# A change to a kernel

A Trainium2 kernel in raw Bass for eight cores. Each change is traced through the code before it is run; then its result is given, and at the end why.

## The inputs

From the reference program:

~~~python
D_MODEL = 1024
BATCH = 1
SEQ = 2048
DEPTH = 1
N_MIXERS = 2
ATTN_HEADS = 16
ATTN_KV_HEADS = 2
ATTN_HEAD_DIM = 64
WINDOW = 128
BLOCK = 128
ATTN_QKV_WIDTH = (ATTN_HEADS + 2 * ATTN_KV_HEADS) * ATTN_HEAD_DIM
MLSTM_HEADS = 8
MLSTM_QK_DIM = 64
MLSTM_V_DIM = 128
CHUNK = 64
MLSTM_IN_WIDTH = MLSTM_HEADS * (2 * MLSTM_QK_DIM + 2 * MLSTM_V_DIM) + 2 * MLSTM_HEADS
D_FF = 2816
CONV_WIDTH = 3
PLE_DIM = 256
LN_EPS = 1e-5
ALPHA = (2.0 * DEPTH) ** 0.25
BETA = (8.0 * DEPTH) ** -0.25
kernel_name = "hybrid_swa_sink_mlstm_convffn_deepnorm"
N_ATTN_LAYERS = _n_layers_of(0)
N_MLSTM_LAYERS = _n_layers_of(1)
_drawn_inputs = setup_inputs
def setup_inputs(seed: int = 0) -> dict:
    key = jax.random.key(seed)
    ks = jax.random.split(key, 24)
    nrm = lambda k, shape: jax.random.normal(k, shape, jnp.float32)
    NA, NM = N_ATTN_LAYERS, N_MLSTM_LAYERS
    f_bias = jnp.broadcast_to(jnp.linspace(3.0, 6.0, MLSTM_HEADS, dtype=jnp.float32), (NM, MLSTM_HEADS))
    mlstm_b_gates = jnp.concatenate(
        [0.1 * nrm(ks[8], (NM, MLSTM_HEADS)), f_bias + 0.1 * nrm(ks[9], (NM, MLSTM_HEADS))], axis=-1)
    return {
        "x": nrm(ks[0], (BATCH, SEQ, D_MODEL)),
        "p": nrm(ks[1], (DEPTH, BATCH, SEQ, PLE_DIM)),
        "attn_w_qkv": nrm(ks[2], (NA, D_MODEL, ATTN_QKV_WIDTH)) * D_MODEL ** -0.5,
        "attn_b_qkv": 0.02 * nrm(ks[3], (NA, ATTN_QKV_WIDTH)),
        "attn_sinks": 0.5 * nrm(ks[4], (NA, ATTN_HEADS)),
        "attn_w_o": nrm(ks[5], (NA, ATTN_HEADS * ATTN_HEAD_DIM, D_MODEL)) * (ATTN_HEADS * ATTN_HEAD_DIM) ** -0.5 * BETA,
        "mlstm_w_in": nrm(ks[6], (NM, D_MODEL, MLSTM_IN_WIDTH)) * D_MODEL ** -0.5,
        "mlstm_b_gates": mlstm_b_gates,
        "mlstm_w_out": nrm(ks[7], (NM, MLSTM_HEADS * MLSTM_V_DIM, D_MODEL)) * (MLSTM_HEADS * MLSTM_V_DIM) ** -0.5 * BETA,
        "ln1_g": 1.0 + 0.02 * nrm(ks[10], (DEPTH, D_MODEL)),
        "ln1_b": 0.02 * nrm(ks[11], (DEPTH, D_MODEL)),
        "ffn_w_up": nrm(ks[12], (DEPTH, D_MODEL, 2 * D_FF)) * D_MODEL ** -0.5,
        "ffn_conv_w": nrm(ks[13], (DEPTH, CONV_WIDTH, 2 * D_FF)) * CONV_WIDTH ** -0.5,
        "ffn_conv_b": 0.02 * nrm(ks[14], (DEPTH, 2 * D_FF)),
        "ffn_w_down": nrm(ks[15], (DEPTH, D_FF, D_MODEL)) * D_FF ** -0.5 * BETA,
        "ple_w": nrm(ks[16], (DEPTH, PLE_DIM, D_MODEL)) * PLE_DIM ** -0.5,
        "ple_gate_w": nrm(ks[17], (DEPTH, D_MODEL, D_MODEL)) * D_MODEL ** -0.5,
        "ple_gate_b": 0.02 * nrm(ks[18], (DEPTH, D_MODEL)),
        "ln2_g": 1.0 + 0.02 * nrm(ks[19], (DEPTH, D_MODEL)),
        "ln2_b": 0.02 * nrm(ks[20], (DEPTH, D_MODEL)),
    }
def setup_inputs(seed=0):
    import zlib
    import numpy as np
    out = dict(_drawn_inputs(seed))
    spreads = {}
    factors = {'attn_b_qkv': 5.879,
     'attn_sinks': 5.822,
     'ln1_g': 2.987,
     'ln1_b': 2.894,
     'ffn_conv_b': 6.984,
     'ple_gate_b': 64.0,
     'ln2_g': 8.07,
     'ln2_b': 8.379}
    for name, (base, spread) in spreads.items():
        noise = np.random.default_rng([zlib.crc32(name.encode()), seed]).standard_normal(out[name].shape)
        drawn = base * np.exp(spread * noise) if base else spread * noise
        out[name] = __import__('jax').numpy.asarray(drawn.astype(out[name].dtype))
    for name, factor in factors.items():
        out[name] = (out[name] * factor).astype(out[name].dtype)
    return out
~~~

## The kernel

This version passes the check below. Parts that the changes do not touch are left out, as marked.

~~~python
from contextlib import ExitStack
import numpy as np
import concourse.bass as bass
from concourse import mybir
F32 = mybir.dt.float32
F32R = mybir.dt.float32r
ALU = mybir.AluOpType
ACT = mybir.ActivationFunctionType
P = 128
CORES = 8
SEQ, D = 2048, 1024
HEADS, KV, HD = 16, 2, 64
PAIRS = HEADS // KV
FF, PLE = 2816, 256
WINDOW, CONV = 128, 3
KT = D // P
NF = FF // P
HALF = 512
TOK = SEQ // CORES
TB = TOK // P
HALO = CONV - 1
NQ = HALO + TOK
NK = WINDOW + NQ
HK = HALO + P
HR = HALO * PAIRS
ALPHA = 2.0 ** 0.25
EPS = 1e-5
# ... lines 28 to 36 stand in the diff
EARLY = KT // 2 + 1
# ... lines 38 to 44 stand in the diff
RESIDUAL = [(half, b, part) for half in range(2) for b in range(2) for part in range(3)]
C_CONV = 0
# ... lines 47 to 50 left out
C_BV = C_BK + 1
C_END = C_BV + 1
# ... lines 53 to 73 stand in the diff
               "uu": lambda i: w_up[2 * i + 1], "d": lambda i: w_down[i]}
    with ExitStack() as ctx:
# ... lines 76 to 85 left out
        def new(name, shape, dt=F32):
            return nc.alloc_sbuf_tensor_at(name, shape, dt, offset=room(size(shape)))
        def share(*tensors):
            place = room(max(sum(size(s) for _, s, _ in ts) for ts in tensors))
            made = []
            for ts in tensors:
                o = place
                for name, shape, dt in ts:
                    made.append(nc.alloc_sbuf_tensor_at(name, shape, dt, offset=o))
                    o += size(shape)
            return made
        raw = [new(f"raw{i}", [P, 1024]) for i in range(RAW)]
        split = [[new(f"w{i}{part}", [P, 1024], F32R) for part in ("h", "l")] for i in range(SPLIT)]
        x_raw = new("x_raw", [P, KT, NK])
        xh, xl, x1h, x1l = share([("xh", [P, KT, NK], F32R), ("xl", [P, KT, NK], F32R)],
                                 [("x1h", [P, KT, NQ], F32R), ("x1l", [P, KT, NQ], F32R)])
        qh, ql, g2_b, b2_b, gelu0, gelu1, acth0, acth1, acth2, acth3, actl0, actl1, actl2, actl3, tap0, tap1 = share(
            [("qh", [P, PAIRS, NQ], F32R), ("ql", [P, PAIRS, NQ], F32R)],
# ... lines 104 to 110 stand in the diff
        xs, x1s, qs, os_ = (xh, xl), (x1h, x1l), (qh, ql), (oh, ol)
        acts = ((acth0, actl0), (acth1, actl1), (acth2, actl2), (acth3, actl3))
# ... lines 113 to 120 left out
        g1_b, b1_b, gate_bb = new("g1_b", [P, D]), new("b1_b", [P, D]), new("gate_bb", [P, D])
        cols, table = new("cols", [P, C_END]), new("table", [P, T_END])
        hal = new("hal", [P, H_END])
        ident, ones = new("ident", [P, P]), new("ones", [P, P])
# ... lines 125 to 127 left out
        rden, rden_b = new("rden", [P, 2, TB, KV]), new("rden_b", [P, 2, TB, KV, HD])
        rdenT = new("rdenT", [P, TOK])
# ... lines 130 to 135 stand in the diff
        hz, hsq = new("hz", [P, KT, HALO]), new("hsq", [P, KT, HALO])
        mhalf = new("mhalf", [P, HALO])
        stats, mv = new("stats", [P, TB, KT, 6]), new("mv", [P, TB, 2])
        rstd, shift = new("rstd", [P, TB, 1]), new("shift", [P, TB, 1])
        bank = [ctx.enter_context(nc.psum_tensor(f"bank{i}", [P, HALF], F32)) for i in range(8)]
        def sem(name):
            return ctx.enter_context(nc.semaphore(name))
# ... lines 143 to 149 left out
        rows1_in, rows2_in = sem("rows1_in"), sem("rows2_in")
        w_hi, w_lo_gp, w_lo_ve, w_used = sem("w_hi"), sem("w_lo_gp"), sem("w_lo_ve"), sem("w_used")
# ... lines 152 to 155 left out
        q_sum, q_hi, q_lo = sem("q_sum"), sem("q_hi"), sem("q_lo")
        qk_ps, logits_ok, exps_ok, rden_ok = sem("qk_ps"), sem("logits_ok"), sem("exps_ok"), sem("rden_ok")
        esink_ok, prob_turned, probT_ok = sem("esink_ok"), sem("prob_turned"), [sem("probT_ok0"), sem("probT_ok1")]
        rden_spread, h_read = sem("rden_spread"), sem("h_read")
        pv_ps, rden_turned, rdenT_ok, o_ok, o_hi, o_lo = (sem("pv_ps"), sem("rden_turned"), sem("rdenT_ok"), sem("o_ok"),
                                                          sem("o_hi"), sem("o_lo"))
        hq_zero, hq_ok = sem("hq_zero"), sem("hq_ok")
# ... lines 163 to 170 stand in the diff
        hz_ps, hz_mean, hz_sq, hz_sum, hz_hi, hz_lo = (sem("hz_ps"), sem("hz_mean"), sem("hz_sq"), sem("hz_sum"), sem("hz_hi"),
                                                        sem("hz_lo"))
        gate_ps, gate_sum, gate_sig, resid, rows1_ok = (sem("gate_ps"), sem("gate_sum"), sem("gate_sig"), sem("resid"),
                                                        sem("rows1_ok"))
        resid_in = sem("resid_in")
        tapg_ok, tapu_ok, convg_ok, gelu_ok = sem("tapg_ok"), sem("tapu_ok"), sem("convg_ok"), sem("gelu_ok")
# ... lines 177 to 191 stand in the diff
            return bank[f % 2 * 2 + (kind == "uu")]
        def added_by(f):
            return sum(part > 0 for _, _, part in RESIDUAL[:max(0, f - SUMS_FROM + 1)])
        def early_part(u, i):
            width = len(FIRST) * P if ORDER[u][0] == "e" else HALF
            return slice(i * width, (i + 1) * width)
        def used(kind, i):
            return w_used, UNIT[kind, i] + 1
        def low_done(u):
            return (w_lo_ve, lows_before(u + 1, True)) if low_on_vector(u) else (w_lo_gp, lows_before(u + 1, False))
        def blocks(w):
            return w[:, :].rearrange("p (k m) -> p k m", k=KT)
        def f32(ap):
            return ap.bitcast(F32)
        block = ctx.enter_context(nc.Block())
        @block.sync
        def _(sp):
            def load(u):
                kind, i = ORDER[u]
                if RAW <= u < RAW + EARLY:
                    sp.wait_ge(early_lo, 2 * (u - RAW + 1))
                elif u >= RAW:
                    sp.wait_ge(*low_done(u - RAW))
                sp.dma_start(raw[u % RAW][:, :], weights[kind](i)).then_inc(raw_in[u % RAW], 16)
            def load_early(u, first, end):
                kind, n = ORDER[u]
                s = slice(early_part(u, first).start, early_part(u, end - 1).stop)
                sp.dma_start(raw[u][:, s], weights[kind](n)[:, s]).then_inc(early_in[u][first], 16)
# ... lines 220 to 239 left out
            sp.dma_start(p_raw[:, :, :], pT_in[:, :, :]).then_inc(p_in, 16)
            load(EARLY + 2)
            sp.dma_start(cols[:, 0:C_G1], columns[:, 0:C_G1]).then_inc(conv_in, 16)
            for u in range(EARLY + 3, UNIT["o", 0]):
# ... lines 244 to 249 stand in the diff
            for row, to in ((ln2_g, g2_b), (ln2_b, b2_b)):
                sp.dma_start(to[:, :], row[0, :].partition_broadcast(P)).then_inc(rows2_in, 16)
            for u in range(UNIT["ug", 1], len(ORDER)):
                load(u)
            for i, (b, first, end) in enumerate(OUT_PARTS):
                sp.wait_ge(y_ve, i + 1)
                sp.dma_start(out[b, :, first:end], y[:, b, first:end]).then_inc(stored, 16)
            sp.wait_ge(stored, 16 * len(OUT_PARTS))
        @block.tensor
        def _(pe):
            def mm3(o, a, b, start, stop):
# ... lines 261 to 272 stand in the diff
            def first_units():
                outs = (bank[B_K][:, 0:NK], q_bank(0)[:, 0:NQ], bank[B_V][:, 0:NK])
# ... lines 275 to 286 left out
            def tokens(x, first, n):
                return [lambda k, i=i: x[i][:, k, first:first + n] for i in range(2)]
# ... lines 289 to 313 left out
            def turn_v():
# ... lines 315 to 318 left out
                pe.transpose(bank[B_VT][0:HALO, HALF - P:HALF], v_tmp[:, 0:HALO], ident[:, :]).then_inc(v_turned, 1)
# ... lines 320 to 325 stand in the diff
                        for h in range(KV):
# ... lines 327 to 329 left out
            def weigh_v(j):
# ... lines 331 to 338 stand in the diff
                    slots = slice(1, 3) if t == 1 else slice(t * 3 // 2, t * 3 // 2 + 1)
# ... lines 340 to 343 left out
            def turn_rden(j):
                pe.wait_ge(rden_spread, j + 1)
                for b in range(TB):
                    last = pe.transpose(bank[B_PV[j % 2]][:, TOK + b * P:TOK + (b + 1) * P],
                                        rden_b[:, j % 2, b].rearrange("p h d -> p (h d)"), ident[:, :])
# ... lines 349 to 355 stand in the diff
                                         hqs[a][h * HD:(h + 1) * HD, :],
# ... lines 357 to 359 left out
            def halo_turn_prob():
                pe.wait_ge(h_exp, 1)
                for h in range(KV):
                    pe.transpose(bank[B_H][:, h * HR:(h + 1) * HR], hprob[0:HR, h, HALO:HK], ident[0:HR, 0:HR])
                for h in range(KV):
                    last = pe.transpose(bank[B_H][0:HALO, (KV + h) * HR:(KV + h + 1) * HR], hprob[0:HR, h, 0:HALO],
                                        ident[0:HR, 0:HR])
                last.then_inc(h_turned, 1)
            def halo_weigh_v():
                pe.wait_ge(h_probT, 1)
                for h in range(KV):
                    s = slice(h * HD, (h + 1) * HD)
                    pe.matmul(bank[B_H][0:HR, TOK + h * HD:TOK + (h + 1) * HD], hprobT[:, h, :], v[:, 0, s], start=True, stop=False,
                              skip_group_check=True)
                    last = pe.matmul(bank[B_H][0:HR, TOK + h * HD:TOK + (h + 1) * HD], hprobT_first[0:HALO, h, :], v_first[0:HALO, s],
                                     start=False, stop=True, skip_group_check=True)
                last.then_inc(h_pv, 1)
            def halo_turn_o():
                pe.wait_ge(h_o, 1)
                pe.transpose(bank[B_H][:, 0:HR], ho[0:HR, :], ident[0:HR, 0:HR]).then_inc(h_oT, 1)
            def embed(i, b, k):
                u = UNIT["p", i]
# ... lines 382 to 389 stand in the diff
                if k == 1:
# ... lines 391 to 413 stand in the diff
            def turn_x1(k):
                if k == 1:
                    pe.wait_ge(ple_ok, 2 * TB - 1)
# ... lines 417 to 495 left out
            for j in range(PAIRS - 1):
# ... lines 497 to 505 left out
                if j >= 1:
# ... lines 507 to 531 stand in the diff
            turn_x1(0)
            turn_x1(1)
            for k in range(KT):
                gates(k)
# ... lines 536 to 542 stand in the diff
                    halo_mean(hsq[:, :, :])
# ... lines 544 to 551 left out
        def _(sc):
            def copy(o, i):
                return sc.activation(o, i, ACT.Copy)
            def high(kind, i):
                u = UNIT[kind, i]
                sc.wait_ge(raw_in[u % RAW], 16 * (u // RAW + (u % RAW >= EARLY)))
                if u >= SPLIT:
                    sc.wait_ge(w_used, u - SPLIT + 1)
                copy(split[u % SPLIT][0][:, :], raw[u % RAW][:, :]).then_inc(w_hi, 1)
# ... lines 561 to 583 left out
            def halo_exps():
                sc.wait_ge(h_max, 1)
                for h in range(KV):
                    sc.activation(hprob[0:HR, h, :], hprob[0:HR, h, :], ACT.Exp, scale=hal[0:HR, H_SLOPE + h:H_SLOPE + h + 1],
                                  bias=hbias[0:HR, h:h + 1], accum_out=hden[0:HR, h:h + 1])
                sc.activation(hesink[0:HR, :], hsmx[0:HR, :], ACT.Exp).then_inc(h_exp, 1)
            def prob_out(j):
                sc.wait_ge(prob_turned, j * TB + 1)
                if j >= 1:
                    sc.wait_ge(pv_ps, j)
# ... lines 594 to 600 stand in the diff
                else:
                    sc.wait_ge(*used("p", i))
                copy(ple[:, b, i * HALF:(i + 1) * HALF], bank[B_PLE[i][b]][:, :]).then_inc(ple_ok, 1)
# ... lines 604 to 624 left out
            for j in range(PAIRS):
# ... lines 626 to 631 left out
                exps(j)
# ... lines 633 to 647 stand in the diff
                if j == PAIRS - 2:
# ... lines 649 to 680 stand in the diff
                    sc.wait_ge(hz_sum, 1)
                    copy(x1h[:, :, 0:HALO], hz[:, :, :]).then_inc(hz_hi, 1)
# ... lines 683 to 720 left out
        def _(ve):
            def own():
                ve.drain()
            def low(kind, i):
                u = UNIT[kind, i]
                w = split[u % SPLIT]
                ve.wait_ge(w_hi, u + 1 - EARLY)
                ve.tensor_tensor(w[1][:, :], raw[u % RAW][:, :], f32(w[0][:, :]), ALU.subtract).then_inc(w_lo_ve, 1)
# ... lines 729 to 742 left out
            def logits(j):
                ve.wait_ge(qk_ps, j + 1)
                if j >= 1:
                    ve.wait_ge(prob_turned, TB * j)
                for b in range(TB):
                    for h in range(KV):
                        last = ve.tensor_tensor_reduce(prob[:, b, h, :], bank[B_QK[h]][:, b * 2 * P:(b + 1) * 2 * P],
                                                       table[:, T_DIST + b * 2 * P:T_DIST + (b + 1) * 2 * P],
                                                       -SLOPES[h * PAIRS + j], nsink_b[:, h, j:j + 1],
                                                       ALU.add, ALU.min, negm[:, j % 2, b, h:h + 1])
                    last.then_inc(logits_ok, 1)
# ... lines 754 to 759 left out
            def prob_out(j):
                ve.wait_ge(prob_turned, j * TB + 2)
                if j >= 1:
                    ve.wait_ge(pv_ps, j)
                ve.tensor_copy(probT[:, 2:4].rearrange("p a h q -> p (a h q)"), bank[B_PT[1]][:, :]).then_inc(probT_ok[1], 1)
            def divide_o(j):
                pv = bank[B_PV[j % 2]]
                ve.wait_ge(rdenT_ok, j + 1)
# ... lines 768 to 774 stand in the diff
                ve.tensor_tensor(xl[:, k, :], x_raw[:, k, :], f32(xh[:, k, :]), ALU.subtract).then_inc(x_lo, 1)
# ... lines 776 to 793 left out
            for j in range(PAIRS):
                if j >= 2:
# ... lines 796 to 801 stand in the diff
                        last = ve.tensor_tensor_reduce(hprob[0:HR, h, :], bank[B_HS[h]][0:HR, 0:HK],
# ... lines 803 to 809 stand in the diff
                    low_o(j - 2)
# ... lines 811 to 818 left out
                if j == PAIRS - 1:
                    own()
                    ve.scalar_tensor_tensor(hbias[0:HR, :], hm[0:HR, :], -1.0, hal[0:HR, H_SLOPE:H_SLOPE + KV],
# ... lines 822 to 893 stand in the diff
                                 cols[:, C_B1 + k:C_B1 + k + 1], ALU.mult, ALU.add).then_inc(x1_sum, 1)
# ... lines 895 to 908 left out
            add_x1(0)
# ... lines 910 to 917 stand in the diff
                    add_x1(k + 2)
# ... lines 919 to 951 left out
                old_taps("ug", 0, f, tapg_ok).then_inc(convg_ok, 1)
                old_taps("uu", 1, f, tapu_ok)
# ... lines 954 to 988 left out
        def _(gp):
            gp.memset(ones[:, :], 1.0 / D).then_inc(ones_ok, 1)
            gp.memset(ident[:, :], 0.0).then_inc(const_ok, 1)
            gp.memset(mhalf[:, :], -0.5)
            for i in range(2):
                last = gp.memset(f32(hqs[i][:, :]), 0.0)
            last.then_inc(hq_zero, 1)
            gp.wait_ge(const_ok, 1)
            gp.affine_select(out=ident[:, :], in_=ident[:, :], compare_op=ALU.not_equal, fill=1.0, base=0,
                             pattern=[[-1, P]], channel_multiplier=1).then_inc(ident_ok, 1)
            def lows(first, end):
                for u in range(first, end):
                    if not low_on_vector(u):
                        w = split[u % SPLIT]
                        gp.wait_ge(w_hi, u + 1 - EARLY)
                        gp.tensor_tensor(w[1][:, :], raw[u % RAW][:, :], f32(w[0][:, :]), ALU.subtract).then_inc(w_lo_gp, 1)
# ... lines 1005 to 1012 left out
            for j in range(PAIRS - 1):
                spread_rden(j)
                if j < PAIRS - 2:
                    lows(UNIT["q", 3] + j, UNIT["q", 4] + j)
# ... lines 1017 to 1028 stand in the diff
                return ap.unsqueeze(1).to_broadcast([P, KT, HALO])
            lows(UNIT["g", 3], UNIT["g", 5])
            gp.wait_ge(hz_mean, 1)
# ... lines 1032 to 1041 left out
            gp.drain()
            gp.tensor_tensor(hz[:, :, :], hz[:, :, :], per_block(cols[:, C_B1:C_B1 + KT]), ALU.add)
            gp.drain()
            gp.tensor_scalar(hz[:, :, :], hz[:, :, :], table[:, T_REAL:T_REAL + 1], None, ALU.mult).then_inc(hz_sum, 1)
# ... lines 1046 to 1052 stand in the diff
                gp.tensor_tensor(y[:, b, :], y[:, b, :], b1_b[:, :], ALU.add).then_inc(resid, 1)
                lows(UNIT["d", 2 * b + 1], UNIT["d", 2 * b + 2])
# ... lines 1055 to 1059 left out
    first = core * TOK - before
# ... lines 1061 to 1064 left out
def shape_tables(core):
# ... lines 1066 to 1068 left out
    table = np.zeros((P, T_END), np.float32)
# ... lines 1070 to 1074 left out
    for j in range(PAIRS):
        for h in range(KV):
# ... lines 1077 to 1082 stand in the diff
        for j in range(PAIRS):
# ... lines 1084 to 1087 left out
def kernel(**inputs):
# ... lines 1089 to 1095 left out
    first = np.stack([wkv[0], wq[0], wkv[1]]).reshape(len(FIRST), P, KT // 2, 2, P).transpose(2, 1, 3, 0, 4)
# ... lines 1097 to 1099 left out
    columns = np.concatenate([
        conv.transpose(3, 2, 1, 0).reshape(P, -1), a["ln1_g"][0].reshape(KT, P).T, a["ln1_b"][0].reshape(KT, P).T,
# ... lines 1102 to 1108 stand in the diff
        "w_down": a["ffn_w_down"][0].reshape(NF, P, D),
        "columns": columns,
# ... lines 1111 to 1113 left out
    shared = {name: np.ascontiguousarray(value) for name, value in shared.items()}
    maps = []
    for core in range(CORES):
        table, halo = shape_tables(core)
# ... lines 1118 to 1126 stand in the diff
    build(nc, *args, result)
    done = run_bass_kernel_spmd(nc, maps, core_ids=list(range(CORES)))
    return np.concatenate([r["result"].reshape(TOK, D) for r in done.results], axis=0).reshape(1, SEQ, D)
~~~

## The check

Each version is built for the chip and then run in the instruction-level simulator with its race detector on. The run must end, and the outputs must be finite and agree with the reference within bounds. A version can fail by a data race, a semaphore race, a deadlock, NaN or inf, wrong values, a read of memory that it has not written, or a refusal by the build. The simulator fills memory that was never written with NaN and refuses most reads of bytes that still belong to an earlier tile. The race detector takes semaphore waits and drains, with what follows from them, as order. Queue order serves between TensorE's matmuls and transposes, except in the row-tile case below; on another engine it does not order a compute instruction's write after an earlier compute instruction's read, whatever the distance. It also counts as data races, when nothing orders them, two engines on one PSUM bank and 32-partition quadrant, reads included; two matmuls from different row tiles of one tiling mode into one bank and quadrant; and two Pool instructions in which different Q7 cores both read or both write the same 16 partitions, the cores being counted from each operand's start partition. A wait on an engine's compute instruction covers its earlier compute instructions. Most reads of SBUF or PSUM bytes last written under another tensor's name are refused, padding included.

## Change 1, to the kernel above

~~~diff
--- before.py
+++ after.py
@@ -28,9 +28,10 @@
 MASKED = -1e30
 SLOPES = [2.0 ** (-8.0 * (h + 1) / HEADS) for h in range(HEADS)]
 LATE = 4
+O_FIRST = 4
 FIRST = ("k", "q0", "v")
 ORDER = ([("e", t) for t in range(KT // 2)] + [("q", j) for j in range(1, PAIRS)] + [("p", 0)]
-         + [("o", n) for n in range(KT)] + [("p", 1)] + [("g", k) for k in range(KT)] + [("ug", 0), ("uu", 0)]
+         + [("o", j) for j in range(PAIRS)] + [("p", 1)] + [("g", k) for k in range(KT)] + [("ug", 0), ("uu", 0)]
          + [u for f in range(1, NF - LATE + 1) for u in (("ug", f), ("uu", f), ("d", f - 1))]
          + [u for f in range(NF - LATE + 1, NF) for u in (("ug", f), ("uu", f))] + [("d", f) for f in range(NF - LATE, NF)])
 UNIT = {name: u for u, name in enumerate(ORDER)}
@@ -38,7 +39,7 @@
 X_PARTS = [(0, 1), (1, 2), (2, 4), (4, 6), (6, 7), (7, 8)]
 RAW = 6
 SPLIT = 6
-WARM_START, WARM_LN1 = 16, 5
+WARM_START, WARM_LN1 = 16, 2
 ACTS = LATE
 SUMS_FROM = 6
 OUT_PARTS = [(0, 0, HALF), (0, HALF, D), (1, 0, HALF), (1, HALF, HALF + HALF // 2), (1, HALF + HALF // 2, D)]
@@ -53,21 +54,21 @@
 T_DIST = 0
 T_QS = T_DIST + TB * 2 * P
 T_REAL = T_QS + PAIRS
-T_END = T_REAL + 1
+T_SEL = T_REAL + 1
+T_END = T_SEL + HALO
 H_DIST = 0
 H_SLOPE = H_DIST + HK
 H_INV = H_SLOPE + KV
 H_SINK = H_INV + KV
 H_END = H_SINK + KV
-Z_PARTS = [(0, 4), (4, 6), (6, 7), (7, 8)]
-ZN_PARTS = [(0, 1), (1, 4), (4, 7), (7, 8)]
+ZN_PARTS = [(0, 1), (1, 4), (4, 8)]
 ZN_FIRST = [n for n, _ in ZN_PARTS]
 def low_on_vector(u):
     kind, i = ORDER[u]
-    return (kind == "d" and 1 <= i < NF - LATE) or (kind in ("o", "g") and i % 2 == 1) or (kind, i) == ("ug", 0)
+    return (kind == "d" and 1 <= i < NF - LATE) or (kind in ("o", "g") and i % 2 == 1 and (kind, i) != ("g", 1)) or (kind, i) == ("ug", 0)
 def lows_before(u, vector):
     return sum(low_on_vector(i) == vector for i in range(EARLY, u))
-def build(nc, xT, pT_in, w_first, w_q, w_o, w_ple, w_gate, w_up, w_down, columns, tables, halo_tables, sinks,
+def build(nc, xT, pT_in, w_first, w_q, w_o, w_ple, w_gate, w_up, w_down, x_rows, columns, tables, halo_tables, sinks,
           ln1_g, ln1_b, gate_b, ln2_g, ln2_b, out):
     weights = {"e": lambda i: w_first[i], "q": lambda i: w_q[i - 1], "p": lambda i: w_ple[i],
                "o": lambda i: w_o[i], "g": lambda i: w_gate[i], "ug": lambda i: w_up[2 * i],
@@ -104,7 +105,7 @@
             [("g2_b", [P, D], F32), ("b2_b", [P, D], F32)] + [(f"gelu{i}", [P, TOK], F32) for i in range(2)]
             + [(f"act{part}{i}", [P, TOK], F32R) for part in "hl" for i in range(ACTS)]
             + [(f"tap{i}", [P, TOK], F32) for i in range(2)])
-        oh, ol, zn, gate = share([("oh", [P, PAIRS, NQ], F32R), ("ol", [P, PAIRS, NQ], F32R)],
+        oh, ol, zn, gate = share([("oh", [P, PAIRS, TOK], F32R), ("ol", [P, PAIRS, TOK], F32R)],
                                  [("zn", [P, TB, D], F32), ("gate", [P, TB, D], F32)])
         prob, probT, y = share([("prob", [P, TB, KV, 2 * P], F32), ("probT", [P, 2 * TB, KV, P], F32)],
                                [("y", [P, TB, D], F32)])
@@ -130,6 +131,9 @@
         hprob, hprobT, hprobT_first = new("hprob", [P, KV, HK]), new("hprobT", [P, KV, HR]), new("hprobT_first", [P, KV, HR])
         hqs = [new(f"hq{part}", [P, P], F32R) for part in ("h", "l")]
         ho = new("ho", [P, KV * HD])
+        hoT = new("hoT", [P, PAIRS, 2, HALO], F32R)
+        hsum = new("hsum", [P, HALF])
+        x_tok = new("x_tok", [P, TB, D])
         hsink, hm, hbias, hsmx, hesink, hden, hrden = (
             new(n, [P, KV]) for n in ("hsink", "hm", "hbias", "hsmx", "hesink", "hden", "hrden"))
         hmean, hvar = new("hmean", [P, HALO]), new("hvar", [P, HALO])
@@ -163,8 +167,8 @@
         h_qk, h_max, h_exp, h_turned, h_probT = sem("h_qk"), sem("h_max"), sem("h_exp"), sem("h_turned"), sem("h_probT")
         h_pv, h_o, h_oT, h_hi, h_lo = sem("h_pv"), sem("h_o"), sem("h_oT"), sem("h_hi"), sem("h_lo")
         ple_ps, ple_ok = sem("ple_ps"), sem("ple_ok")
-        z_ok, z_turned, z_read, ln1_ok, zn_ve, zn_act = sem("z_ok"), sem("z_turned"), sem("z_read"), sem("ln1_ok"), sem("zn_ve"), \
-            sem("zn_act")
+        o_ps, ln1_ok, zn_ve, zn_act, x_tok_in = sem("o_ps"), sem("ln1_ok"), sem("zn_ve"), sem("zn_act"), sem("x_tok_in")
+        ho_ps, hsum_ok, hz_turned, hz_ok = sem("ho_ps"), sem("hsum_ok"), sem("hz_turned"), sem("hz_ok")
         x1_turned, x1_sum, x1_hi, x1_lo = sem("x1_turned"), sem("x1_sum"), sem("x1_hi"), sem("x1_lo")
         ln1_var, ln1_rstd, ln2_var, ln2_rstd, hz_var, hz_rstd = (sem("ln1_var"), sem("ln1_rstd"), sem("ln2_var"),
                                                                  sem("ln2_rstd"), sem("hz_var"), sem("hz_rstd"))
@@ -177,15 +181,15 @@
         prod_ok, act_hi, act_lo, down_ps = sem("prod_ok"), sem("act_hi"), sem("act_lo"), sem("down_ps")
         y_ve, stored = sem("y_ve"), sem("stored")
         B_Q, B_QK, B_PT, B_PV, B_V, B_VT = (0, 1), (2, 3), (4, 5), (6, 7), 6, 7
-        B_K, B_H, B_HS = B_PT[0], 0, (0, 6)
-        B_O, B_X1, B_PLE, B_HALO = (0, 1), (1, 2), ((1, 1), (2, 3)), 3
+        B_K, B_H, B_HS = B_PT[0], 0, (0, B_PT[1])
+        B_WARM, B_X1, B_PLE, B_HALO = 1, (1, 2), ((1, 1), (2, 0)), 3
         def rows_bank(b, half):
             return 4 + 2 * half + b
         def z_rows(b, n, end=None):
             end = end or n + 1
-            if n == KT - 1:
-                return bank[B_O[0]][:, b * P:(b + 1) * P]
             return bank[rows_bank(b, n // 4)][:, n % 4 * P:(n % 4 + end - n) * P]
+        def halo_sums():
+            return bank[B_HALO][:, HALF // 2:HALF // 2 + KT * HALO].rearrange("p (k t) -> p k t", k=KT)
         def q_bank(j):
             return bank[B_Q[(j + 1) % 2]]
         def up_bank(kind, f):
@@ -244,6 +248,8 @@
                 load(u)
             for row, to in ((ln1_g, g1_b), (ln1_b, b1_b), (gate_b, gate_bb)):
                 sp.dma_start(to[:, :], row[0, :].partition_broadcast(P)).then_inc(rows1_in, 16)
+            for b in range(TB):
+                sp.dma_start(x_tok[:, b, :], x_rows[b]).then_inc(x_tok_in, 16)
             for u in range(UNIT["o", 0], UNIT["ug", 1]):
                 load(u)
             sp.wait_ge(*used("o", 0))
@@ -261,12 +267,10 @@
                 pe.matmul(o, a[0], b[0], start=start, stop=False, skip_group_check=True)
                 pe.matmul(o, a[0], b[1], start=False, stop=False, skip_group_check=True)
                 return pe.matmul(o, a[1], b[0], start=False, stop=stop, skip_group_check=True)
-            def stationary(u, o, x, x_ready=None):
+            def stationary(u, o, x):
                 pe.wait_ge(*low_done(u))
                 w = split[u % SPLIT]
                 for k in range(KT):
-                    if x_ready == o_lo and k == PAIRS - 1:
-                        pe.wait_ge(o_lo, PAIRS)
                     last = mm3(o, [blocks(w[i])[:, k, :] for i in range(2)], [x[i](k) for i in range(2)],
                                k == 0, k == KT - 1)
                 last.then_inc(w_used, 1)
@@ -320,6 +324,8 @@
             def turn_prob(j):
                 for b in range(TB):
                     pe.wait_ge(exps_ok, j * TB + b + 1)
+                    if (j, b) == (PAIRS - 1, 1):
+                        pe.wait_ge(h_read, 1)
                     if j >= 1:
                         pe.wait_ge(probT_ok[b], j)
                     for kt in range(2):
@@ -331,8 +337,6 @@
                 pe.wait_ge(v_ok, 1)
                 if j >= 2:
                     pe.wait_ge(o_lo, j - 1)
-                if j == PAIRS - 2:
-                    pe.wait_ge(h_read, 1)
                 for b in range(TB):
                     pe.wait_ge(probT_ok[b], j + 1)
                 for t, first, end in ((1, 0, TOK), (0, 0, P), (2, P, TOK)):
@@ -349,7 +353,8 @@
                 last.then_inc(rden_turned, 1)
             def halo_scores():
                 pe.wait_ge(hq_ok, 1)
-                pe.wait_ge(o_lo, PAIRS - 3)
+                pe.wait_ge(q_lo, PAIRS)
+                pe.wait_ge(probT_ok[1], PAIRS - 1)
                 for n, (a, e) in enumerate(((0, 0), (0, 1), (1, 0))):
                     for h in range(KV):
                         last = pe.matmul(bank[B_HS[h]][:, 0:HK],
@@ -382,8 +387,8 @@
                 if (b, k) == (0, 0):
                     pe.wait_ge(*low_done(u))
                     pe.wait_ge(p_lo, 1)
-                if k == 0 and (i, b) != (0, 0):
-                    pe.wait_ge(ple_ok, 1 if i == 0 else 2)
+                if (i, b, k) == (0, 1, 0):
+                    pe.wait_ge(ple_ok, 1)
                 w = split[u % SPLIT]
                 last = mm3(bank[B_PLE[i][b]][:, :], [ps_[e][:, k, b * P:(b + 1) * P] for e in range(2)],
                            [w[e][:, k * HALF:(k + 1) * HALF] for e in range(2)], k == 0, k == 1)
@@ -391,23 +396,37 @@
                     last.then_inc(w_used if b == TB - 1 else ple_ps, 1)
             def keep_warm(n):
                 for _ in range(n):
-                    pe.matmul(bank[B_O[1]][:, 0:P], ones[:, :], ones[:, :], start=True, stop=True, skip_group_check=True)
-            def project_o(n):
-                if n == 0:
-                    pe.wait_ge(h_lo, 1)
-                    pe.wait_ge(o_lo, PAIRS - 1)
-                if n == 1:
-                    pe.wait_ge(ple_ok, TB)
-                if n >= 2:
-                    pe.wait_ge(z_ok, n - 1)
-                stationary(UNIT["o", n], bank[B_O[n % 2]][:, 0:NQ], tokens(os_, 0, NQ), o_lo)
-            def turn_z(n):
-                pe.wait_ge(z_ok, n + 1)
-                if n == Z_PARTS[1][1]:
-                    pe.wait_ge(z_read, 2)
-                for b in range(TB):
-                    last = pe.transpose(z_rows(b, n), x_raw[:, n, NK - TOK + b * P:NK - TOK + (b + 1) * P], ident[:, :])
-                last.then_inc(z_turned, 1)
+                    pe.matmul(bank[B_WARM][:, 0:P], ones[:, :], ones[:, :], start=True, stop=True, skip_group_check=True)
+            def project_o(j, b, half, last_use):
+                u = UNIT["o", j]
+                pe.wait_ge(*low_done(u))
+                pe.wait_ge(o_lo, PAIRS if half or j >= O_FIRST else j + 1)
+                w = split[u % SPLIT]
+                last = mm3(bank[rows_bank(b, half)][:, :], [os_[i][:, j, b * P:(b + 1) * P] for i in range(2)],
+                           [w[i][:, half * HALF:(half + 1) * HALF] for i in range(2)], j == 0, j == PAIRS - 1)
+                if last_use:
+                    last.then_inc(w_used, 1)
+                return last
+            def project_halo(first, end):
+                pe.wait_ge(h_lo, 1)
+                for j in range(first, end):
+                    w = split[UNIT["o", j] % SPLIT]
+                    for i in range(2):
+                        for half in range(2):
+                            g = (2 * i + half) * 32
+                            last = pe.matmul(bank[B_HALO][0:2 * HALO, :], hoT[:, j, :, :].rearrange("p a t -> p (a t)"),
+                                             w[i][:, half * HALF:(half + 1) * HALF], start=j == 0, stop=j == PAIRS - 1,
+                                             skip_group_check=True)
+                if end == PAIRS:
+                    last.then_inc(ho_ps, 1)
+            def turn_halo():
+                pe.wait_ge(hsum_ok, 1)
+                for k in range(KT):
+                    for i in range(2):
+                        g = (2 * i + k // 4) * 32
+                        last = pe.matmul(halo_sums()[:, k, :], hsum[g:g + 2 * HALO, k % 4 * P:(k % 4 + 1) * P],
+                                         table[g:g + 2 * HALO, T_SEL:T_SEL + HALO], start=i == 0, stop=i == 1, skip_group_check=True)
+                last.then_inc(hz_turned, 1)
             def wait_normalised(part):
                 pe.wait_ge(zn_ve, part + 1)
                 pe.wait_ge(zn_act, part + 1)
@@ -507,25 +526,39 @@
                     weigh_v(j - 1)
                     turn_rden(j - 1)
                 turn_prob(j)
+            scores(PAIRS - 1)
             halo_scores()
-            scores(PAIRS - 1)
             embed(0, 1, 0)
             weigh_v(PAIRS - 2)
             turn_rden(PAIRS - 2)
             turn_prob(PAIRS - 1)
-            halo_turn_prob()
             embed(0, 1, 1)
-            halo_weigh_v()
             weigh_v(PAIRS - 1)
-            halo_turn_o()
-            turn_rden(PAIRS - 1)
-            for n in range(KT):
-                project_o(n)
-                if n >= 1:
-                    turn_z(n - 1)
+            for j in range(O_FIRST):
+                for b in range(TB):
+                    project_o(j, b, 0, False)
+                if j == 0:
+                    halo_turn_prob()
+                    turn_rden(PAIRS - 1)
+                elif j == 1:
+                    halo_weigh_v()
+                elif j == 2:
+                    halo_turn_o()
+            project_halo(0, O_FIRST)
+            for j in range(O_FIRST):
+                for b in range(TB):
+                    project_o(j, b, 1, b == TB - 1)
+            for b in range(TB):
+                for half in range(2):
+                    if (b, half) == (TB - 1, 1):
+                        project_halo(O_FIRST, PAIRS)
+                    for j in range(O_FIRST, PAIRS):
+                        last = project_o(j, b, half, (b, half) == (TB - 1, 1))
+                    if (b, half) != (TB - 1, 1):
+                        last.then_inc(o_ps, 1)
             embed(1, 0, 0)
-            turn_z(KT - 1)
             embed(1, 0, 1)
+            turn_halo()
             for k in range(2):
                 embed(1, 1, k)
             keep_warm(WARM_LN1)
@@ -536,7 +569,7 @@
                 if k + 2 < KT:
                     turn_x1(k + 2)
                 if k == 0:
-                    pe.wait_ge(ple_ok, 2 * TB)
+                    pe.wait_ge(hz_ok, 1)
                     halo_mean(x_raw[:, :, NK - NQ:NK - TOK])
                 if k == 2:
                     pe.wait_ge(hz_sq, 1)
@@ -594,7 +627,7 @@
                 copy(probT[:, 0:2].rearrange("p a h q -> p (a h q)"), bank[B_PT[0]][:, :]).then_inc(probT_ok[0], 1)
             def o_high(j):
                 sc.wait_ge(o_ok, j + 1)
-                copy(oh[:, j, HALO:NQ], bank[B_PV[j % 2]][:, 0:TOK]).then_inc(o_hi, 1)
+                copy(oh[:, j, :], bank[B_PV[j % 2]][:, 0:TOK]).then_inc(o_hi, 1)
             def ple_out(i, b):
                 if b == 0:
                     sc.wait_ge(ple_ps, i + 1)
@@ -633,15 +666,17 @@
                 if j + 1 < PAIRS:
                     q_high(j + 1)
                 else:
+                    prob_out(PAIRS - 1)
                     halo_exps()
-                    prob_out(PAIRS - 1)
                 exp_sink(j)
                 if j + 3 < PAIRS:
                     high("q", j + 3)
                 elif j + 3 == PAIRS:
                     high("p", 0)
-                else:
-                    high("o", j + 2 - PAIRS)
+                elif j == PAIRS - 2:
+                    high("o", 0)
+                if j == PAIRS - 2:
+                    high("o", 1)
                 if j == 1:
                     sc.wait_ge(p_in, 16)
                     copy(ps_[0][:, :, :], p_raw[:, :, :]).then_inc(p_hi, 1)
@@ -649,32 +684,34 @@
                     ple_out(0, 0)
             rden_out(PAIRS - 2)
             o_high(PAIRS - 2)
-            sc.wait_ge(h_oT, 1)
-            copy(oh[:, :, 0:HALO], bank[B_H][:, 0:HR].rearrange("p (t j) -> p j t", t=HALO)).then_inc(h_hi, 1)
+            high("o", 2)
             rden_out(PAIRS - 1)
             o_high(PAIRS - 1)
+            sc.wait_ge(h_oT, 1)
+            copy(hoT[:, :, 0, :], bank[B_H][:, 0:HR].rearrange("p (t j) -> p j t", t=HALO)).then_inc(h_hi, 1)
             ple_out(0, 1)
-            for n in range(2, KT):
+            for n in range(2 + 1, PAIRS):
                 high("o", n)
             high("p", 1)
-            for k in range(3):
-                high("g", k)
-            ple_out(1, 0)
+            high("g", 0)
+            sc.wait_ge(*used("o", PAIRS - 1))
             sc.wait_ge(ln1_ok, 1)
             def normalise_z(part):
                 n, end = ZN_PARTS[part]
-                if part == len(ZN_PARTS) - 1:
-                    sc.wait_ge(zn_ve, part + 1)
-                sc.activation(zn[:, 1, n * P:end * P], z_rows(1, n, end), ACT.Identity, scale=rstd[:, 1, :],
-                              bias=shift[:, 1, :]).then_inc(zn_act, 1)
-            normalise_z(0)
-            normalise_z(1)
+                sc.activation(zn[:, 0, n * P:end * P], z_rows(0, n, end), ACT.Identity, scale=rstd[:, 0, :],
+                              bias=shift[:, 0, :]).then_inc(zn_act, 1)
+            for part in range(2):
+                normalise_z(part)
+            sc.wait_ge(ho_ps, 1)
+            copy(hsum[:, :], bank[B_HALO][:, :]).then_inc(hsum_ok, 1)
+            high("g", 1)
+            ple_out(1, 0)
+            normalise_z(2)
             ple_out(1, 1)
+            high("g", 2)
             for k in range(KT):
                 sc.wait_ge(x1_sum, k + 1)
                 copy(x1h[:, k, HALO:NQ], bank[B_X1[k % 2]][:, 0:TOK]).then_inc(x1_hi, 1)
-                if k in (0, 1):
-                    normalise_z(k + 2)
                 if k + 3 < KT:
                     high("g", k + 3)
                 if k == KT - 2:
@@ -768,7 +805,7 @@
                 ve.tensor_tensor(pv[:, 0:TOK], pv[:, 0:TOK], rdenT[:, :], ALU.mult).then_inc(o_ok, 1)
             def low_o(j):
                 ve.wait_ge(o_hi, j + 1)
-                ve.tensor_tensor(ol[:, j, HALO:NQ], bank[B_PV[j % 2]][:, 0:TOK], f32(oh[:, j, HALO:NQ]),
+                ve.tensor_tensor(ol[:, j, :], bank[B_PV[j % 2]][:, 0:TOK], f32(oh[:, j, :]),
                                  ALU.subtract).then_inc(o_lo, 1)
             for k in range(KT):
                 ve.wait_ge(x_hi, k + 1)
@@ -796,6 +833,7 @@
                     divide_o(j - 2)
                 if j >= 1:
                     prob_out(j - 1)
+                logits(j)
                 if j == PAIRS - 1:
                     ve.wait_ge(h_qk, 1)
                     for h in range(KV):
@@ -803,7 +841,6 @@
                                                        hal[0:HR, H_DIST:H_DIST + HK], 1.0, hsink[0:HR, h:h + 1],
                                                        ALU.add, ALU.max, hm[0:HR, h:h + 1])
                     last.then_inc(h_read, 1)
-                logits(j)
                 if j + 1 < PAIRS:
                     add_q(j + 1)
                 if j >= 2:
@@ -822,72 +859,69 @@
                                             ALU.mult, ALU.mult)
                     own()
                     ve.tensor_tensor(hsmx[0:HR, :], hal[0:HR, H_SINK:H_SINK + KV], hbias[0:HR, :], ALU.add).then_inc(h_max, 1)
-                    ve.wait_ge(h_turned, 1)
-                    ve.tensor_copy(hprobT[:, :, :].rearrange("p h r -> p (h r)"), bank[B_H][:, 0:KV * HR])
-                    ve.tensor_copy(hprobT_first[0:HALO, :, :].rearrange("p h r -> p (h r)"),
-                                   bank[B_H][0:HALO, KV * HR:2 * KV * HR]).then_inc(h_probT, 1)
+                    low("o", 1)
                     prob_out(PAIRS - 1)
                 inverse(j)
+            divide_o(PAIRS - 2)
+            low_o(PAIRS - 2)
             ve.wait_ge(h_exp, 1)
             ve.tensor_tensor(hden[0:HR, :], hden[0:HR, :], hesink[0:HR, :], ALU.add)
             own()
             ve.reciprocal(hrden[0:HR, :], hden[0:HR, :])
-            own()
+            ve.wait_ge(h_turned, 1)
+            ve.tensor_copy(hprobT[:, :, :].rearrange("p h r -> p (h r)"), bank[B_H][:, 0:KV * HR])
+            ve.tensor_copy(hprobT_first[0:HALO, :, :].rearrange("p h r -> p (h r)"),
+                           bank[B_H][0:HALO, KV * HR:2 * KV * HR]).then_inc(h_probT, 1)
+            divide_o(PAIRS - 1)
+            low_o(PAIRS - 1)
+            low("o", 3)
             ve.wait_ge(h_pv, 1)
             ve.tensor_tensor(ho[0:HR, :].rearrange("r (h d) -> r h d", h=KV),
                              bank[B_H][0:HR, TOK:TOK + KV * HD].rearrange("r (h d) -> r h d", h=KV),
                              hrden[0:HR, :].unsqueeze(2).to_broadcast([HR, KV, HD]), ALU.mult).then_inc(h_o, 1)
-            divide_o(PAIRS - 2)
-            low_o(PAIRS - 2)
             ve.wait_ge(h_hi, 1)
-            ve.tensor_tensor(ol[:, :, 0:HALO], bank[B_H][:, 0:HR].rearrange("p (t j) -> p j t", t=HALO),
-                             f32(oh[:, :, 0:HALO]), ALU.subtract).then_inc(h_lo, 1)
-            divide_o(PAIRS - 1)
-            low_o(PAIRS - 1)
-            low("o", 1)
+            ve.tensor_tensor(hoT[:, :, 1, :], bank[B_H][:, 0:HR].rearrange("p (t j) -> p j t", t=HALO),
+                             f32(hoT[:, :, 0, :]), ALU.subtract).then_inc(h_lo, 1)
             def ln_stats(b, part, src):
                 return ve.bn_stats(stats[:, b, part, :], src)
-            def ln1_stats(first, end):
-                for b in range(TB):
-                    for n in range(first, end):
-                        last = ln_stats(b, n, z_rows(b, n))
-                return last
             def ln_var(b, parts):
                 return ve.bn_aggr(mv[:, b, :], stats[:, b, 0:parts, :])
             def ln_shift(b):
                 return ve.scalar_tensor_tensor(shift[:, b, :], mv[:, b, 0:1], -1.0, rstd[:, b, :], ALU.mult, ALU.mult)
-            for n in range(KT):
-                if n in (KT - 2, KT - 1):
-                    first, end = Z_PARTS[n - KT + 2]
-                    ve.wait_ge(z_turned, end)
-                    ln1_stats(first, end).then_inc(z_read, 1)
-                ve.wait_ge(*used("o", n))
-                ve.scalar_tensor_tensor(x_raw[:, n, NK - NQ:NK], x_raw[:, n, NK - NQ:NK], ALPHA, bank[B_O[n % 2]][:, 0:NQ],
-                                        ALU.mult, ALU.add).then_inc(z_ok, 1)
-                if n % 2 == 0 and n + 3 < KT:
-                    low("o", n + 3)
-                if n == 1:
-                    ve.wait_ge(rows1_in, 16 * 3)
-                    ve.tensor_scalar(g1_b[:, :], g1_b[:, :], ALPHA, None, ALU.mult)
-                    ve.tensor_scalar(b1_b[:, :], b1_b[:, :], ALPHA, None, ALU.mult).then_inc(rows1_ok, 1)
-                if n == 5:
-                    low("g", 1)
-            for n, end in Z_PARTS[2:]:
-                ve.wait_ge(z_turned, end)
-                ln1_stats(n, end)
-            own()
+            low("o", 5)
+            ve.wait_ge(rows1_in, 16 * 3)
+            ve.tensor_scalar(g1_b[:, :], g1_b[:, :], ALPHA, None, ALU.mult)
+            ve.tensor_scalar(b1_b[:, :], b1_b[:, :], ALPHA, None, ALU.mult).then_inc(rows1_ok, 1)
+            low("o", 7)
+            ve.wait_ge(x_tok_in, 16 * TB)
             for b in range(TB):
-                ln_var(b, KT)
-            own()
-            ve.tensor_scalar(rstd[:, :, 0], mv[:, :, 1], EPS, None, ALU.add).then_inc(ln1_var, 1)
-            ve.wait_ge(ln1_rstd, 1)
-            ln_shift(1).then_inc(ln1_ok, 1)
+                for half in range(2):
+                    if (b, half) == (TB - 1, 1):
+                        ve.wait_ge(*used("o", PAIRS - 1))
+                    else:
+                        ve.wait_ge(o_ps, 2 * b + half + 1)
+                    z = bank[rows_bank(b, half)][:, :]
+                    ve.scalar_tensor_tensor(z, x_tok[:, b, half * HALF:(half + 1) * HALF], ALPHA, z, ALU.mult, ALU.add)
+                    own()
+                    ln_stats(b, half, z)
+                own()
+                ln_var(b, 2)
+                own()
+                ve.tensor_scalar(rstd[:, b, :], mv[:, b, 1:2], EPS, None, ALU.add).then_inc(ln1_var, 1)
+                if b == 0:
+                    ve.wait_ge(ln1_rstd, 1)
+                    ln_shift(0).then_inc(ln1_ok, 1)
+            ve.wait_ge(ln1_rstd, 2)
             def normalise_z(part):
                 n, end = ZN_PARTS[part]
-                ve.tensor_scalar(zn[:, 0, n * P:end * P], z_rows(0, n, end), mv[:, 0, 0:1], rstd[:, 0, :],
+                ve.tensor_scalar(zn[:, 1, n * P:end * P], z_rows(1, n, end), mv[:, 1, 0:1], rstd[:, 1, :],
                                  ALU.subtract, ALU.mult).then_inc(zn_ve, 1)
             normalise_z(0)
             normalise_z(1)
+            def halo_z():
+                halo = x_raw[:, :, NK - NQ:NK - TOK]
+                ve.wait_ge(hz_turned, 1)
+                ve.scalar_tensor_tensor(halo, halo, ALPHA, halo_sums(), ALU.mult, ALU.add).then_inc(hz_ok, 1)
             def add_x1(k):
                 ve.wait_ge(x1_turned, k + 1)
                 ve.tensor_scalar(bank[B_X1[k % 2]][:, 0:TOK], bank[B_X1[k % 2]][:, 0:TOK], cols[:, C_G1 + k:C_G1 + k + 1],
@@ -910,8 +944,8 @@
             add_x1(1)
             low_x1(0)
             normalise_z(2)
-            normalise_z(3)
             low_x1(1)
+            halo_z()
             for k in range(KT):
                 halo_ln1(k)
                 if k + 2 < KT:
@@ -1017,12 +1051,13 @@
                 if j == 1:
                     gp.wait_ge(p_hi, 1)
                     gp.tensor_tensor(ps_[1][:, :, :], p_raw[:, :, :], f32(ps_[0][:, :, :]), ALU.subtract).then_inc(p_lo, 1)
-            gp.wait_ge(h_max, 1)
             lows(UNIT["o", 0], UNIT["o", 1])
             spread_rden(PAIRS - 1)
-            lows(UNIT["o", 1], UNIT["g", 3])
-            gp.wait_ge(ln1_var, 1)
-            gp.tensor_tensor(rstd[:, :, 0], rstd[:, :, 0], mhalf[:, 0:TB], ALU.pow).then_inc(ln1_rstd, 1)
+            lows(UNIT["o", 1], UNIT["g", 1])
+            for b in range(TB):
+                gp.wait_ge(ln1_var, b + 1)
+                gp.tensor_tensor(rstd[:, b, :], rstd[:, b, :], mhalf[:, 0:1], ALU.pow).then_inc(ln1_rstd, 1)
+            lows(UNIT["g", 1], UNIT["g", 3])
             def per_block(ap):
                 return ap.unsqueeze(2).to_broadcast([P, KT, HALO])
             def per_token(ap):
@@ -1046,7 +1081,7 @@
             gp.wait_ge(rows1_ok, 1)
             lows(UNIT["ug", 0], UNIT["d", 0])
             for b in range(TB):
-                gp.wait_ge(zn_act if b else zn_ve, len(ZN_PARTS))
+                gp.wait_ge(zn_ve if b else zn_act, len(ZN_PARTS))
                 gp.tensor_tensor(y[:, b, :], zn[:, b, :], g1_b[:, :], ALU.mult)
                 lows(UNIT["d", 2 * b], UNIT["d", 2 * b + 1])
                 gp.drain()
@@ -1077,6 +1112,8 @@
             table[h * HD:(h + 1) * HD, T_QS + j] = HD ** -0.5 / SLOPES[h * PAIRS + j]
     table[:, T_REAL] = core > 0
     halo = np.zeros((HR, H_END - KV), np.float32)
+    for row in range(P):
+        table[row, T_SEL + row % HALO] = 1.0
     for t in range(HALO):
         d = P + t - np.arange(HK)
         halo[t * PAIRS:(t + 1) * PAIRS, H_DIST:H_DIST + HK] = np.where((d >= 0) & (d < WINDOW), -d, MASKED)
@@ -1102,7 +1139,7 @@
         bq.transpose(0, 2, 1).reshape(P, PAIRS), bkv.T], axis=1)
     shared = {
         "w_first": first.reshape(KT // 2, P, -1), "w_q": wq[1:],
-        "w_o": a["attn_w_o"][0].reshape(KV, PAIRS, HD, KT, P).transpose(3, 0, 2, 1, 4).reshape(KT, P, D),
+        "w_o": a["attn_w_o"][0].reshape(KV, PAIRS, HD, D).transpose(1, 0, 2, 3).reshape(PAIRS, P, D),
         "w_ple": a["ple_w"][0].reshape(2, P, 2, HALF).transpose(2, 1, 0, 3).reshape(2, P, D),
         "w_gate": a["ple_gate_w"][0].reshape(KT, P, D),
         "w_up": a["ffn_w_up"][0].reshape(KT, P, 2, NF, P).transpose(3, 2, 1, 0, 4).reshape(2 * NF, P, D),
@@ -1118,9 +1155,9 @@
         sinks = np.concatenate([heads.T] * HALO, axis=0)
         maps.append({
             "xT": feature_blocks(halo_and_tokens(x, core, NK - TOK)), "pT": feature_blocks(halo_and_tokens(p, core, 0)),
-            "tables": table, "halo_tables": np.ascontiguousarray(np.concatenate([halo, sinks], axis=1)), **shared})
+            "x_rows": np.ascontiguousarray(x[core * TOK:(core + 1) * TOK].reshape(TB, P, D)), "tables": table, "halo_tables": np.ascontiguousarray(np.concatenate([halo, sinks], axis=1)), **shared})
     nc = bacc.Bacc("TRN2", target_bir_lowering=False, num_devices=1)
-    names = ["xT", "pT", "w_first", "w_q", "w_o", "w_ple", "w_gate", "w_up", "w_down", "columns", "tables", "halo_tables", "sinks",
+    names = ["xT", "pT", "w_first", "w_q", "w_o", "w_ple", "w_gate", "w_up", "w_down", "x_rows", "columns", "tables", "halo_tables", "sinks",
              "ln1_g", "ln1_b", "gate_b", "ln2_g", "ln2_b"]
     args = [nc.dram_tensor(n, maps[0][n].shape, F32, kind="ExternalInput").ap() for n in names]
     result = nc.dram_tensor("result", (TB, P, D), F32, kind="ExternalOutput").ap()
~~~

### Trace

1. The hunks, in order.
   - O_FIRST = 4. `ORDER` keeps eight "o" units, now indexed by head pair.
   - WARM_LN1 falls from 5 to 2.
   - T_SEL adds two columns to `table`. Z_PARTS goes, and ZN_PARTS has three parts.
   - ("g", 1) moves its low half to Pool. `x_rows` is a new input.
   - oh/ol shrink to TOK columns. `hoT`, `hsum` and `x_tok` are new.
   - Semaphores o_ps, x_tok_in, ho_ps, hsum_ok, hz_turned and hz_ok replace the z_ and turn ones.
   - B_HS becomes (0, 5), B_PLE[1] becomes (2, 0), and bank 3 takes the halo sums.
   - SP loads x_tok.
   - TensorE: new waits in turn_prob and halo_scores; project_o rewritten; project_halo and turn_halo added; schedule reordered.
   - ScalarE: reordered; writes hoT and hsum; normalises block 0.
   - VectorE: reordered; LN1 statistics taken in PSUM; halo_z added.
   - Pool: one pow per block.
   - Host: T_SEL, w_o layout, x_rows.

2. Unit numbers: e is 0..3, q1..q7 are 4..10, p0 = 11, o0..o7 = 12..19, p1 = 20, g0 = 21. With SPLIT = 6, `high("o", 1)` waits w_used >= 8 (q4 used), and `high("o", 2)` waits 9. `high("o", 6)` is u = 18 and waits 13 (o0), `high("o", 7)` waits 14 (o1), `high("g", 0)` waits 16 (o3). The first four w_used increments of the "o" units come in the half-1 loop `project_o(j, b, 1, b == TB - 1)`. That loop needs o_lo = 8, h_lo and the lows of o0..o3. VectorE issues `low("o", 3)` after low_o(7) and before `ve.wait_ge(h_pv, 1)`. No cycle is seen here.

3. Can LN1 deadlock? VectorE's b = 0 part needs o_ps 1 and 2, then increments ln1_var. Pool reaches that wait after the low of g0, whose high precedes ScalarE's wait on ln1_ok. ScalarE then waits ho_ps, which TensorE gives before its last four project_o calls. The increments of ln1_rstd (1, 2) match the waits. This closes.

4. PSUM handovers.
   - Bank 5 holds the head-1 halo scores. TensorE writes it after `pe.wait_ge(probT_ok[1], PAIRS - 1)`, and turn_prob(7, 1) waits h_read.
   - Banks 4 and 5 take project_o half 0 after weigh_v(7), which waits probT_ok[b] >= 8.
   - Banks 6 and 7 take half 1 after o_lo >= 8.
   - Bank 0 takes embed(1, 1) after h_lo, met in project_halo.
   - Bank 3 was last read by logits(7), which precedes h_lo's producer on VectorE, so the wait covers it.

5. A drain is removed after `ve.reciprocal(hrden[0:HR, :], hden[0:HR, :])`. Is the read of hrden in the `ho` product unordered? The copy that increments h_probT is later on VectorE. TensorE waits for it in halo_weigh_v, then increments h_pv, and VectorE waits h_pv before reading hrden. A wait on an instruction covers its earlier ones, so this closes. The new `ln_stats` read of `z` has `own()` between.

6. Moved memory. zn shares with oh/ol. ScalarE writes it after `sc.wait_ge(*used("o", PAIRS - 1))`, and VectorE waits the same value in its last trip, so every reader of oh/ol is finished. x_tok is waited at 16 * TB. w_o as (PAIRS, P, D) has rows h*64+d, matching the layout of oh. z_rows(b, 4, 8) lies in one bank.

7. project_halo for j = 0: `g = (2 * i + half) * 32` gives 0, 32, 64, 96, yet the output is `bank[B_HALO][0:2 * HALO, :]`, partitions 0..3 every time. Is g used elsewhere in that loop? No printed line uses it. With `start=j == 0`, four starts overwrite the same four rows, leaving low-weight half 1. From j = 1 to 7 all four products, both halves and both weight parts, add there. By the Trainium skill's PSUM page, first_mm clears the bits and overwrites, and later matmuls add. The sums are therefore mixed.

8. ScalarE then does `copy(hsum[:, :], bank[B_HALO][:, :])`. Partitions 4..127 still hold head-1 scores of pair 7: written, finite, and under the same tensor name `bank3`, so no read is refused. turn_halo reads hsum rows 32..35, 64..67 and 96..99, which are old scores. halo_z puts the result into the halo columns of x_raw, and `T_REAL` zeroes it only on core 0. On the other seven cores the two conv history tokens are wrong. Finite wrong values follow, if the run reaches the comparison.

9. turn_halo itself: `hsum[g:g + 2 * HALO, ...]` has K = 4 rows starting at g, with M = 128 and two columns out. For k = 0, i = 0 uses g = 0, and i = 1 uses g = 64. Both write `halo_sums()[:, 0, :]`, bank 3, all four quadrants. For k = 4 the starts are 32 and 96. The row group follows the operands' start partition, as the Trainium skill's TensorE page states, so these are different row tiles of one 32-row mode. Is there a wait between them? The loop holds only `pe.matmul`, and the sole increment is `last.then_inc(hz_turned, 1)` after it. Queue order does not serve across row tiles, and the check counts two such matmuls into one bank and quadrant as a data race. The Trainium skill's PSUM page says that such writes give silently wrong sums at 1-2 columns, so narrow outputs are no shelter.

10. Do the other small matmuls have the same shape? halo_scores starts at rows 0 and 64 but sends h = 0 to bank 0 and h = 1 to bank 5. halo_weigh_v mixes K = 128 and K = 2, the latter at row 0, which is not two row tiles of one mode. Only turn_halo crosses row tiles in one bank.

11. Operands: hsum and table are both F32 and start at the same partition, a multiple of 32. `rearrange("p a t -> p (a t)")` on hoT[:, j] is four contiguous columns. T_SEL is filled for all rows. Nothing here is refused by a stated rule. The space total cannot be formed from the printed lines.

12. Two faults hold on every schedule: the unused g (wrong halo sums) and the row tiles of turn_halo in bank 3. The wrong values show only at the comparison after the run, while the race detector meets the matmuls of turn_halo during it. The forecast is a data race first, with wrong values behind it, and the alternative outcome is wrong values should the detector let those matmuls by.

Verdict before the run: it fails with a data race (chance of passing: 3 in 100).

### Result

The version deadlocked.

~~~text
DeadlockException: Deadlock detected!
simulate(): machine quiescent with 26 timeline(s) still parked — deadlock:
  core 0 I-1043: parked on SemWait { wait: SyncWait { sync_type: semaphore, id: 180, ant_name: Some("h_o"), wait_mode: sem_ge_imm, wait_value: Some(1), wait_reg: None }, receive_overhead_ns: 29 }
  core 0 I-206: parked on SemWait { wait: SyncWait { sync_type: semaphore, id: 138, ant_name: Some("w_lo_ve"), wait_mode: sem_ge_imm, wait_value: Some(2), wait_reg: None }, receive_overhead_ns: 0 }
  core 0 I-3084: parked on SemWait { wait: SyncWait { sync_type: semaphore, id: 181, ant_name: Some("h_oT"), wait_mode: sem_ge_imm, wait_value: Some(1), wait_reg: None }, receive_overhead_ns: 8 }
  core 0 I-3866: parked on SemWait { wait: SyncWait { sync_type: semaphore, id: 136, ant_name: Some("w_hi"), wait_mode: sem_ge_imm, wait_value: Some(11), wait_reg: None }, receive_overhead_ns: 7 }
[cut]
~~~

## Trying a fix

Step 2 saw no cycle, but the message shows one. TensorE waits h_o >= 1 in halo_turn_o; ScalarE waits h_oT >= 1. The wait for w_hi >= 11 is `low("o", 3)`: unit 15, 15 + 1 - 5 = 11, on VectorE. It stands before the `ho` product that gives h_o, while ScalarE's moved schedule issues `high("o", 3)` only after its h_oT wait. The cycle is VectorE, ScalarE, TensorE. SP's w_lo_ve >= 2, to load g0, merely follows. A repair can put `low("o", 3)` behind h_lo; TensorE first needs it after halo_turn_o. Steps 7 to 9 hold two further faults, mended too: both halves share four rows, and turn_halo crosses row tiles. Separate banks 3 and 1, copied to spent x_tok rows 0..3, cure both.

~~~diff
--- before.py
+++ after.py
@@ -133,5 +133,4 @@
         ho = new("ho", [P, KV * HD])
         hoT = new("hoT", [P, PAIRS, 2, HALO], F32R)
-        hsum = new("hsum", [P, HALF])
         x_tok = new("x_tok", [P, TB, D])
         hsink, hm, hbias, hsmx, hesink, hden, hrden = (
@@ -410,12 +409,13 @@
             def project_halo(first, end):
                 pe.wait_ge(h_lo, 1)
+                pe.wait_ge(ple_ok, TB)
                 for j in range(first, end):
                     w = split[UNIT["o", j] % SPLIT]
                     for i in range(2):
                         for half in range(2):
-                            g = (2 * i + half) * 32
-                            last = pe.matmul(bank[B_HALO][0:2 * HALO, :], hoT[:, j, :, :].rearrange("p a t -> p (a t)"),
-                                             w[i][:, half * HALF:(half + 1) * HALF], start=j == 0, stop=j == PAIRS - 1,
-                                             skip_group_check=True)
+                            to = bank[B_WARM if half else B_HALO]
+                            last = pe.matmul(to[0:2 * HALO, :], hoT[:, j, :, :].rearrange("p a t -> p (a t)"),
+                                             w[i][:, half * HALF:(half + 1) * HALF], start=(j, i) == (0, 0),
+                                             stop=(j, i) == (PAIRS - 1, 1), skip_group_check=True)
                 if end == PAIRS:
                     last.then_inc(ho_ps, 1)
@@ -423,8 +423,6 @@
                 pe.wait_ge(hsum_ok, 1)
                 for k in range(KT):
-                    for i in range(2):
-                        g = (2 * i + k // 4) * 32
-                        last = pe.matmul(halo_sums()[:, k, :], hsum[g:g + 2 * HALO, k % 4 * P:(k % 4 + 1) * P],
-                                         table[g:g + 2 * HALO, T_SEL:T_SEL + HALO], start=i == 0, stop=i == 1, skip_group_check=True)
+                    last = pe.matmul(halo_sums()[:, k, :], x_tok[0:2 * HALO, 0, k * P:(k + 1) * P],
+                                     table[0:2 * HALO, T_SEL:T_SEL + HALO], start=True, stop=True, skip_group_check=True)
                 last.then_inc(hz_turned, 1)
             def wait_normalised(part):
@@ -704,5 +702,6 @@
                 normalise_z(part)
             sc.wait_ge(ho_ps, 1)
-            copy(hsum[:, :], bank[B_HALO][:, :]).then_inc(hsum_ok, 1)
+            copy(x_tok[0:2 * HALO, 0, 0:HALF], bank[B_HALO][0:2 * HALO, :])
+            copy(x_tok[0:2 * HALO, 0, HALF:D], bank[B_WARM][0:2 * HALO, :]).then_inc(hsum_ok, 1)
             high("g", 1)
             ple_out(1, 0)
@@ -875,5 +874,4 @@
             divide_o(PAIRS - 1)
             low_o(PAIRS - 1)
-            low("o", 3)
             ve.wait_ge(h_pv, 1)
             ve.tensor_tensor(ho[0:HR, :].rearrange("r (h d) -> r h d", h=KV),
@@ -889,4 +887,5 @@
             def ln_shift(b):
                 return ve.scalar_tensor_tensor(shift[:, b, :], mv[:, b, 0:1], -1.0, rstd[:, b, :], ALU.mult, ALU.mult)
+            low("o", 3)
             low("o", 5)
             ve.wait_ge(rows1_in, 16 * 3)
~~~

With `low("o", 3)` after h_lo, h_o no longer depends on `high("o", 3)`. Bank 1 is written after ple_ok reaches 2, and next after hsum_ok. The x_tok block 0 rows are spent once ln1_ok arrives. Each halo half sums both weight parts in its own bank, and turn_halo uses row tile 0 only. Removing hsum lowers the space total. The remaining risk is in later gate and LN1 code, part of it left out, which the deadlocked run may never have reached. Chance of passing: 73 in 100.

The patched version passed the check.

The run confirms that the patched version ends with values within bounds; it was not run on a chip. The patch cures the deadlock by moving VectorE's `low("o", 3)` behind h_lo. It gives up that low's place ahead of the halo product. The wait for ple_ok that it adds in `project_halo` is not part of that cure: it keeps the new halo sums in bank 1 behind ScalarE's read of the embedding there. Issuing `high("o", 3)` before ScalarE's h_oT wait would also break the ring. The hunks for `project_halo` and `turn_halo` were not tested alone.

## Why change 1 failed

Each engine meets its waits in program order, and here they form a ring. In the kernel before the change, VectorE gave h_o before any "o" low, so the same ScalarE wait was harmless. A chip would hang too; the Trainium skill's hang page names an unsatisfiable set of semaphore waits as a cause.

The trace in hindsight. Step 2 went wrong. It quoted both ends on VectorE, "`low("o", 3)` after low_o(7) and before `ve.wait_ge(h_pv, 1)`", then wrote "No cycle is seen here". It computed the w_used waits of the highs but never asked what stands before `high("o", 3)` on ScalarE. The diff prints `sc.wait_ge(h_oT, 1)` above that loop.

Step 3 tested only the LN1 chain for deadlock. Step 12 then ranked faults located in `project_halo` and `turn_halo`. TensorE reaches neither, because it parks in `halo_turn_o` before both, so its statement that the race detector meets the matmuls of `turn_halo` during the run was false.

Steps 7 and 9 named two further faults, the unused `g` and the row tiles sharing bank 3. The deadlocked run stopped before it could show either. The patched version mends both together with the deadlock, so no run shows what either does alone.

To carry over. When an instruction that waits is moved ahead of one that increments a semaphore on the same engine, as a low half was moved ahead of the halo product here, find where the awaited increment is issued on the other engine. Follow every wait in front of it back to its producer before ranking later faults.
